# A change to a kernel

A Trainium2 kernel in Tile for eight cores. Each change is traced through the code before it is run; then its result is given, and at the end why.

## The inputs

From the reference program:

~~~python
D_MODEL = 2048
BATCH = 1
SEQ = 256
DEPTH = 2
GRID_W = 64
CTX_LEN = 256
N_MIXERS = 3
HEAD_DIM = 128
N_HEADS = D_MODEL // HEAD_DIM
N_KV_HEADS = 4
GQA_GROUP = N_HEADS // N_KV_HEADS
Q_BLOCK = 128
ROPE_THETA = 10000.0
D_FF = -(-8 * D_MODEL // (3 * 256)) * 256
HYENA_EMB = 33
HYENA_ORDER = 64
HYENA_FAST_DECAY = 0.3
HYENA_SLOW_DECAY = 1.5
HYENA_TARGET = 1e-2
N_MOD = 6
NORM_EPS = 1e-6
F32 = jnp.float32
kernel_name = 'hybrid_hyena_shortconv_gqa_dit_trunk'
_drawn_inputs = setup_float32
def setup_float32(seed: int = 0) -> dict:
    key = jax.random.key(0)
    n_a = len(range(0, DEPTH, N_MIXERS))
    n_b = len(range(1, DEPTH, N_MIXERS))
    n_c = len(range(2, DEPTH, N_MIXERS))
    keys = iter(jax.random.split(key, 40))
    def nrm(shape, scale):
        return jax.random.normal(next(keys), shape, F32) * scale
    d, f = D_MODEL, D_FF
    qkv_cols = (N_HEADS + 2 * N_KV_HEADS) * HEAD_DIM
    return {
        'x': nrm((BATCH, SEQ, d), 1.0),
        'c': nrm((BATCH, d), 1.0),
        'ctx': nrm((BATCH, CTX_LEN, d), 1.0),
        'c_ctx': nrm((d,), 1.0),
        'norm1_g': 1.0 + nrm((DEPTH, d), 0.02),
        'norm2_g': 1.0 + nrm((DEPTH, d), 0.02),
        'w_mod': nrm((DEPTH, d, N_MOD * d), 0.5 * d ** -0.5),
        'b_mod': nrm((DEPTH, N_MOD * d), 0.02),
        'ffn_w_gate': nrm((DEPTH, d, f), d ** -0.5),
        'ffn_w_up': nrm((DEPTH, d, f), d ** -0.5),
        'ffn_w_down': nrm((DEPTH, f, d), f ** -0.5),
        'hy_w_in': nrm((n_a, d, 3 * d), d ** -0.5),
        'hy_b_in': nrm((n_a, 3 * d), 0.02),
        'hy_short_w': nrm((n_a, 3, 3 * d), 3 ** -0.5),
        'hy_short_b': nrm((n_a, 3 * d), 0.02),
        'hy_f_w1': nrm((n_a, HYENA_EMB, HYENA_ORDER), HYENA_EMB ** -0.5),
        'hy_f_b1': nrm((n_a, HYENA_ORDER), 0.1),
        'hy_f_w2': nrm((n_a, HYENA_ORDER, HYENA_ORDER), HYENA_ORDER ** -0.5),
        'hy_f_b2': nrm((n_a, HYENA_ORDER), 0.1),
        'hy_f_w3': nrm((n_a, HYENA_ORDER, HYENA_ORDER), HYENA_ORDER ** -0.5),
        'hy_f_b3': nrm((n_a, HYENA_ORDER), 0.1),
        'hy_f_w4': nrm((n_a, HYENA_ORDER, 2 * d), 0.01),
        'hy_f_freq': 1.0 + nrm((n_a, HYENA_ORDER), 0.02),
        'hy_skip': nrm((n_a, d), 1.0),
        'hy_w_out': nrm((n_a, d, d), d ** -0.5),
        'hy_b_out': nrm((n_a, d), 0.02),
        'sc_w_in': nrm((n_b, d, 3 * d), d ** -0.5),
        'sc_conv_w': nrm((n_b, 3, d), 3 ** -0.5),
        'sc_w_out': nrm((n_b, d, d), d ** -0.5),
        'at_w_qkv': nrm((n_c, d, qkv_cols), d ** -0.5),
        'at_q_g': 1.0 + nrm((n_c, HEAD_DIM), 0.02),
        'at_k_g': 1.0 + nrm((n_c, HEAD_DIM), 0.02),
        'at_w_o': nrm((n_c, d, d), d ** -0.5),
        'final_g': 1.0 + nrm((d,), 0.02),
    }
def setup_float32(seed=0):
    import zlib
    import numpy as np
    out = dict(_drawn_inputs(seed))
    spreads = {}
    factors = {'norm1_g': 2.882,
     'norm2_g': 6.739,
     'hy_b_in': 3.446,
     'hy_short_b': 3.93,
     'hy_f_b1': 3.921,
     'hy_f_b2': 3.534,
     'hy_f_b3': 2.883,
     'hy_f_freq': 8.0,
     'hy_b_out': 45.847,
     'final_g': 8.09}
    for name, (base, spread) in spreads.items():
        noise = np.random.default_rng([zlib.crc32(name.encode()), seed]).standard_normal(out[name].shape)
        drawn = base * np.exp(spread * noise) if base else spread * noise
        out[name] = jnp.asarray(drawn.astype(out[name].dtype))
    for name, factor in factors.items():
        out[name] = (out[name] * factor).astype(out[name].dtype)
    return out
def setup_inputs():
    return {k: jnp.asarray(v).astype(jnp.bfloat16) for k, v in setup_float32(0).items()}
~~~

## The kernel

This version passes the check below.

~~~python
import math
import ml_dtypes
import numpy as np
import concourse.bass as bass
import concourse.tile as tile
from concourse import mybir
BF = mybir.dt.bfloat16
F32 = mybir.dt.float32
I32 = mybir.dt.int32
ACT = mybir.ActivationFunctionType
ALU = mybir.AluOpType
AX = mybir.AxisListType
ALL = ("core_a", "core_b", "hbm")
D = 2048
T = 256
FS = 704
EPS = 1e-6
GROUP = [list(range(8))]
V_BMOD, V_N1, V_N2, V_BIN, V_SW, V_SB, V_SKIP, V_BOUT, V_SCW, V_FG = (
    0, 12, 14, 16, 19, 28, 31, 32, 33, 36)
NV = 37
def input_shard_spec():
    return {
        "x": (None, None, ALL),
        "norm1_g": (None, ALL),
        "norm2_g": (None, ALL),
        "ffn_w_gate": (None, None, ALL),
        "ffn_w_up": (None, None, ALL),
        "ffn_w_down": (None, ALL, None),
        "hy_skip": (None, ALL),
        "hy_w_out": (None, None, ALL),
        "hy_b_out": (None, ALL),
        "sc_conv_w": (None, None, ALL),
        "sc_w_out": (None, None, ALL),
        "final_g": (ALL,),
    }
def _consts():
    n = 2 * T
    s = np.arange(T)
    f = np.arange(T)
    ang = 2.0 * np.pi * np.outer(s, f) / n
    C = np.cos(ang)
    S = np.sin(ang)
    S[:, 0] = (-1.0) ** s
    fwd = np.concatenate([C, S], axis=1)
    ic = np.cos(ang.T) * 2.0 / n
    ic[0] = 1.0 / n
    isn = np.sin(ang.T) * 2.0 / n
    isn[0] = ((-1.0) ** s) / n
    inv = np.concatenate([ic, isn], axis=1)
    t = np.linspace(0.0, 1.0, T, dtype=np.float32)[:, None]
    bands = 16
    omega = (2.0 * math.pi * np.arange(T, dtype=np.float32)[:, None] / T).astype(np.float32)
    fb = np.linspace(1e-4, bands - 1, bands, dtype=np.float32)[None, :]
    z = np.concatenate([t, np.cos(fb * omega), -np.sin(fb * omega)], axis=-1).astype(np.float32)
    max_decay = math.log(1e-2) / 0.3
    min_decay = math.log(1e-2) / 1.5
    deltas = np.linspace(min_decay, max_decay, D, dtype=np.float32)
    decay = np.exp(-t * np.abs(deltas)[None, :]).astype(np.float32)
    b = lambda a: np.ascontiguousarray(a).astype(ml_dtypes.bfloat16)
    return dict(fwd=b(fwd), inv=b(inv), zT=np.ascontiguousarray(z.T), decay=b(decay),
                idb=b(np.eye(128)), idf=np.eye(128, dtype=np.float32))
def chunk(t0, n, pieces=None):
    st = n + 2 + (n % 2)
    pieces = pieces or [(t0, n)]
    return dict(t0=t0, n=n, st=st, pieces=pieces, L=2 * st + 2 * len(pieces))
def kernel(tc, ins, outs):
    nc = tc.nc
    with tc.manual_schedule(engines={mybir.EngineType.PE, mybir.EngineType.SP, mybir.EngineType.Pool}):
        _body(tc, nc, ins, outs[0])
def _body(tc, nc, ins, out):
    v_, s_, t_ = nc.vector, nc.scalar, nc.tensor
    cst = {k: nc.inline_tensor(a, name=f"c_{k}") for k, a in _consts().items()}
    pools = []
    def open_pool(cm):
        pools.append(cm)
        return cm.__enter__()
    one = open_pool(tc.sbuf_pool(name="one", bufs=1))
    wk = open_pool(tc.sbuf_pool(name="wk", bufs=2))
    w8p = open_pool(tc.sbuf_pool(name="w8p", bufs=11))
    wgp = open_pool(tc.sbuf_pool(name="wgp", bufs=1))
    pm = open_pool(tc.psum_pool(name="pm", bufs=6))
    px = open_pool(tc.psum_pool(name="px", bufs=2))
    def bank(shape=None, dt=F32):
        return pm.tile(shape or [128, 512], dt, name="mm", tag="mm")
    def misc(shape=None, dt=F32):
        return px.tile(shape or [128, 512], dt, name="ms", tag="ms")
    wdma = []
    def load(dst, src, depth=4):
        i = nc.sync.dma_start(out=dst, in_=src)
        if len(wdma) >= depth:
            tc.add_manual_dep(
                i.ins, wdma[-depth].ins.name,
                mybir.DependencyInfo(mybir.DependencyClass.Sync, mybir.DependencyReason.DATA),
                reason="throttle")
        wdma.append(i)
        return i
    pid = nc.sync.partition_id()
    def cols(ap, k):
        return ap[:, bass.ds(pid * 256 + k * D, 256)] if k is not None else ap[:, bass.ds(pid * 256, 256)]
    c_row = one.tile([16, 128], BF, name="c_row")
    s_.dma_start(out=c_row[:], in_=ins["c"].rearrange("o (k p) -> (o k) p", p=128))
    hA = w8p.tile([128, 4096], BF, name="w8", tag="w8")
    fwd = hA[:, 0:1024].rearrange("p (a f) -> p a f", a=2)
    inv = hA[:, 1024:2048].rearrange("p (a f) -> p a f", a=2)
    s_.dma_start(out=fwd, in_=cst["fwd"].rearrange("(a p) f -> p a f", p=128))
    idb = one.tile([128, 128], BF, name="idb")
    s_.dma_start(out=idb[:], in_=cst["idb"][:, :])
    vr0 = one.tile([16, 256], BF, name="vr0")
    s_.dma_start(out=vr0[V_N1:V_N1 + 2, :], in_=ins["norm1_g"][:, :])
    s_.dma_start(out=vr0[V_N2:V_N2 + 2, :], in_=ins["norm2_g"][:, :])
    hB = w8p.tile([128, 4096], BF, name="w8", tag="w8")
    x_tm = hB[:, 2048:2560].rearrange("p (a c) -> p a c", a=2)
    s_.dma_start(out=x_tm, in_=ins["x"].rearrange("o (t p) c -> p (o t) c", p=128))
    vrow = one.tile([NV - 16, 256], BF, name="vrow")
    def slot():
        return w8p.tile([128, 4096], BF, name="w8", tag="w8")
    wm, w_in, w_out, w_gu, w_dn = {}, {}, {}, {}, {}
    def load_cols(dst, src, k):
        v = dst[:].rearrange("p (kt c) -> p kt c", c=256)
        s2 = src.rearrange("(kt p) c -> p kt c", p=128)
        for h in range(4):
            sl = s2[:, 4 * h:4 * h + 4, :]
            load(v[:, 4 * h:4 * h + 4, :], sl if k is None else sl[:, :, bass.ds(pid * 256 + k * D, 256)])
        return v
    def load_mod(l, k):
        wm[l, k] = load_cols(slot(), ins["w_mod"][l], k)
    def load_in(l, k):
        w_in[l, k] = load_cols(slot(), ins["hy_w_in" if l == 0 else "sc_w_in"][0], k)
    def load_out(l):
        w_out[l] = load_cols(slot(), ins["hy_w_out" if l == 0 else "sc_w_out"][0], None)
    def load_gu(l):
        g = ins["ffn_w_gate"][l].rearrange("(kt p) c -> p kt c", p=128)
        u = ins["ffn_w_up"][l].rearrange("(kt p) c -> p kt c", p=128)
        tl = []
        for gi, (c0, w, step) in enumerate(((0, 320, 4), (320, 384, 4))):
            t = wgp.tile([128, 16, 2 * w], BF, name=f"gu{gi}", tag=f"gu{gi}")
            for h in range(0, 16, step):
                hs = slice(h, h + step)
                load(t[:, hs, 0:w], g[:, hs, c0:c0 + w])
                load(t[:, hs, w:2 * w], u[:, hs, c0:c0 + w])
            tl.append(t)
        w_gu[l] = tl
    def load_dn(l):
        src = ins["ffn_w_down"][l]
        tl = []
        for m in range(3):
            w = slot()[:].rearrange("p (a c) -> p a c", a=2)
            tl.append(w)
            for a in range(2):
                kt = 2 * m + a
                if kt < 5:
                    r0 = kt * 128 if kt < 2 else kt * 128 + 64
                    for hh in range(2):
                        cs = slice(hh * 1024, hh * 1024 + 1024)
                        load(w[:, a, cs], src[r0:r0 + 128, cs])
                else:
                    load(w[64:128, a, :], src[256:320, :])
        w_dn[l] = tl
    hC = slot()
    v_.memset(hC[:, 0:2], 0.0)
    decay = hA[:, 2048:2560].rearrange("p (a f) -> p a f", a=2)
    fw4 = hA[0:64, 2560:3072].rearrange("p (a f) -> p a f", a=2)
    kf = hA[:, 3072:3584].rearrange("p (a f) -> p a f", a=2)
    kb = hA[:, 3584:4096].rearrange("p (a f) -> p a f", a=2)
    nkb = hB[:, 2560:3072].rearrange("p (a f) -> p a f", a=2)
    KA = hB[:, 0:1024].rearrange("p (a f) -> p a f", a=2)
    KB = hB[:, 1024:2048].rearrange("p (a f) -> p a f", a=2)
    hyM = hB[:, 2048:4096].rearrange("p (a b f) -> p a b f", a=2, b=4)
    hyu = hC[:, 0:1536].rearrange("p (a f) -> p a f", a=6)
    hyvx = hC[:, 1536:2048].rearrange("p (a f) -> p a f", a=2)
    hyuT = hC[:, 2048:2560].rearrange("p (a f) -> p a f", a=2)
    hd = [hC[0:64, 2560:3072].bitcast(F32), hC[0:64, 3072:3584].bitcast(F32)]
    zT = hC[0:33, 3584:4096].bitcast(F32)
    g_ = nc.gpsimd
    fw1 = one.tile([33, 64], BF, name="fw1")
    g_.dma_start(out=fw1[:], in_=ins["hy_f_w1"][0])
    g_.dma_start(out=zT, in_=cst["zT"][:, :])
    fv_row = one.tile([4, 64], BF, name="fv_row")
    fw23 = one.tile([64, 2, 64], BF, name="fw23")
    for i, nm in enumerate(("hy_f_b1", "hy_f_b2", "hy_f_b3", "hy_f_freq")):
        (s_ if i % 2 else g_).dma_start(out=fv_row[i:i + 1, :], in_=ins[nm][:, :])
    g_.dma_start(out=fw23[:, 0, :], in_=ins["hy_f_w2"][0])
    g_.dma_start(out=fw23[:, 1, :], in_=ins["hy_f_w3"][0])
    idf = one.tile([128, 128], F32, name="idf")
    def vr(i, n):
        return vrow[i - 16:i - 16 + n, :]
    s_.dma_start(out=vr(V_SKIP, 1), in_=ins["hy_skip"][:, :])
    s_.dma_start(out=vr(V_BOUT, 1), in_=ins["hy_b_out"][:, :])
    s_.dma_start(out=vr(V_SCW, 3), in_=ins["sc_conv_w"][0])
    s_.dma_start(out=vr(V_FG, 1), in_=ins["final_g"].rearrange("(o c) -> o c", o=1))
    load_mod(0, 1)
    nc.sync.dma_start(out=vr0[V_BMOD:V_BMOD + 12, :], in_=cols(ins["b_mod"].rearrange("l (k c) -> (l k) c", c=D), None))
    load_mod(0, 0)
    nc.sync.dma_start(out=vr(V_BIN, 3), in_=cols(ins["hy_b_in"].rearrange("o (k c) -> (o k) c", c=D), None))
    nc.sync.dma_start(out=vr(V_SW, 9), in_=cols(ins["hy_short_w"].rearrange("o j (k c) -> (o j k) c", c=D), None))
    nc.sync.dma_start(out=vr(V_SB, 3), in_=cols(ins["hy_short_b"].rearrange("o (k c) -> (o k) c", c=D), None))
    nc.sync.dma_start(
        out=fw4, in_=ins["hy_f_w4"][0].rearrange("h (b c) -> h b c", c=D)[:, :, bass.ds(pid * 256, 256)])
    nc.sync.dma_start(out=decay, in_=cst["decay"].rearrange("(a p) c -> p a c", p=128)[:, :, bass.ds(pid * 256, 256)])
    load_in(0, 2)
    load_in(0, 1)
    load_in(0, 0)
    load(inv, cst["inv"].rearrange("(a p) f -> p a f", p=128))
    load_mod(0, 2)
    load_mod(0, 4)
    load_mod(0, 3)
    load_out(0)
    load_gu(0)
    load_mod(0, 5)
    load_dn(0)
    for k in (1, 0, 2):
        load_mod(1, k)
    load_in(1, 2)
    load_in(1, 1)
    load_mod(1, 4)
    load_in(1, 0)
    load_mod(1, 3)
    load_out(1)
    load_mod(1, 5)
    load_gu(1)
    load_dn(1)
    v_.tensor_copy(idf[:], idb[:])
    ones_b = one.tile([128, 1], BF, name="ones_b")
    v_.memset(ones_b[:], 1.0)
    ones_f = one.tile([128, 128], F32, name="ones_f")
    v_.memset(ones_f[:], math.sqrt(D))
    sc = one.tile([128, 16], BF, name="sc")
    p = misc([128, 1024], BF)
    t_.transpose(p[:, 0:16], c_row[:], idb[0:16, 0:16])
    s_.activation(sc[:], p[:, 0:16], ACT.Silu)
    xs = one.tile([128, 2, 256], F32, name="xs")
    for j in range(2):
        p = misc([128, 1024], BF)
        for tt in range(2):
            t_.transpose(p[:, tt * 128:(tt + 1) * 128], x_tm[:, tt, j * 128:(j + 1) * 128], idb[:])
        v_.tensor_copy(xs[:, j, :], p[:, 0:256])
    vc = one.tile([128, 2, NV], F32, name="vc")
    def vcol(idx, j):
        return vc[:, j, idx:idx + 1]
    md = one.tile([128, 2, 12], F32, name="md")
    def mod_mm(l, k):
        w = wm[l, k]
        p = misc()
        for j in range(2):
            for kt in range(16):
                t_.matmul(p[:, j:j + 1], w[:, kt, j * 128:(j + 1) * 128], sc[:, kt:kt + 1],
                          start=kt == 0, stop=kt == 15)
        i = l * 6 + k
        v_.tensor_tensor(md[:, :, i:i + 1], p[:, 0:2].unsqueeze(2), vc[:, :, V_BMOD + i:V_BMOD + i + 1], ALU.add)
    gg = one.tile([128, 2, 4], F32, name="gg")
    def make_g(i, l, k, vbase):
        m = l * 6 + k
        v_.scalar_tensor_tensor(gg[:, :, i:i + 1], md[:, :, m:m + 1], 1.0, vc[:, :, vbase + l:vbase + l + 1],
                                ALU.add, ALU.mult)
    mdc = lambda l, k: [md[:, j, l * 6 + k:l * 6 + k + 1] for j in range(2)]
    ggc = lambda i: [gg[:, j, i:i + 1] for j in range(2)]
    CH_IN = chunk(0, 256, [(0, 128), (128, 128)])
    CH0 = [chunk(0, 129, [(0, 128), (128, 1)]), chunk(129, 127)]
    CH1 = [chunk(0, 128), chunk(128, 128)]
    XL = 272
    buf_a = one.tile([128, 2, 8 * XL], BF, name="buf_a")
    buf_b = one.tile([128, 2, 8 * 260], BF, name="buf_b")
    r_in = buf_a[:].rearrange("p c f -> p (c f)")[:, 0:8 * 520].rearrange("p (r f) -> p r f", r=8)
    buf_c = one.tile([128, 2, 8 * XL], BF, name="buf_c")
    r_sh = one.tile([128, 8, 2], BF, name="r_sh")
    r_ya = [buf_a[:, c, :].rearrange("p (r f) -> p r f", r=8) for c in range(2)]
    r_yc = [buf_c[:, c, :].rearrange("p (r f) -> p r f", r=8) for c in range(2)]
    r_yl = [r_ya, r_yc]
    r_z = [buf_b[:, c, :].rearrange("p (r f) -> p r f", r=8) for c in range(2)]
    def gather(cc, i, dst, src):
        inc = cc.remote_dma_broadcast_einops(dst, src, remote_sem=cc.sems[i], repeat="R p f -> S p R f")
        cc.wait_inc(cc.sems[i], inc, acquire=[dst])
    def scatter(cc, i, dst, src):
        inc = cc.remote_dma_broadcast_einops(dst, src, remote_sem=cc.sems[i], rearrange="R p S f -> S p R f")
        cc.wait_inc(cc.sems[i], inc, acquire=[dst])
    def send_x(x, g, sh, ch):
        n, st, t0, L = ch["n"], ch["st"], ch["t0"], ch["L"]
        snd = wk.tile([128, 530], BF, name="snd", tag="snd")
        sq = wk.tile([128, 2, 256], BF, name="sq", tag="sq")
        v_.memset(snd[:, 0:L].rearrange("p (a b) -> p a b", b=2)[:, st:, :], 0.0)
        for j in range(2):
            v_.memset(snd[:, j * st + n:(j + 1) * st], 0.0)
            if sh is not None:
                v_.tensor_copy(snd[:, j * st + n:j * st + n + 1], sh[j])
        for j in range(2):
            s_.activation(sq[:, j, 0:n], x[:, j, t0:t0 + n], ACT.Square)
            v_.tensor_scalar(snd[:, j * st:j * st + n], x[:, j, t0:t0 + n], g[j], None, ALU.mult)
        return snd, sq
    def send_ss(cc, i, dst, snd, sq, ch, L=None):
        st, t0, L = ch["st"], ch["t0"], L or ch["L"]
        for q, (a, m) in enumerate(ch["pieces"]):
            p = misc()
            for j in range(2):
                t_.matmul(p[0:m, 0:1], sq[:, j, a - t0:a - t0 + m], ones_b[:], start=j == 0, stop=j == 1)
            o = 2 * st + 2 * q
            v_.tensor_copy(snd[0:m, o:o + 2].bitcast(F32), p[0:m, 0:1])
        gather(cc, i, dst[:, :, 0:L].bitcast(F32), snd[:, 0:L].bitcast(F32))
    def rstd(ssv, npc):
        rs = wk.tile([128, 2], F32, name="rs", tag="rs")
        v_.tensor_reduce(rs[:, 0:npc], ssv, AX.X, ALU.add)
        h = wk.tile([128, 2], F32, name="rsh", tag="rsh")
        v_.tensor_scalar(h[:, 0:npc], rs[:, 0:npc], D * EPS, 0.5, ALU.add, ALU.mult)
        y = wk.tile([128, 2], F32, name="rsy", tag="rsy")
        v_.tensor_scalar(y[:, 0:npc].bitcast(I32), h[:, 0:npc].bitcast(I32), -0.5, float(0x5F376908 - (1 << 22)),
                         ALU.mult, ALU.add)
        for cst_ in (1.50087896, 1.50000057):
            for q in range(npc):
                v_.scalar_tensor_tensor(rs[:, q:q + 1], y[:, q:q + 1], h[:, q:q + 1], y[:, q:q + 1], ALU.mult, ALU.mult)
            v_.scalar_tensor_tensor(y[:, 0:npc], rs[:, 0:npc], cst_, y[:, 0:npc], ALU.subtract, ALU.mult)
        return y
    def rstd_prep(dst, ch):
        st, L = ch["st"], ch["L"]
        y = rstd(dst[:, :, 2 * st:L].bitcast(F32).rearrange("p r i -> p i r"), len(ch["pieces"]))
        dgs = []
        for q, (a, m) in enumerate(ch["pieces"]):
            dg = wk.tile([128, 128], F32, name="dg", tag=f"dg{q}")
            v_.tensor_scalar(dg[0:m, 0:m], idf[0:m, 0:m], y[0:m, q:q + 1], None, ALU.mult)
            dgs.append(dg)
        return dgs
    def rstd_rows(dgs, ch):
        n = ch["n"]
        rb = wk.tile([128, 256], F32, name="rb", tag="rb")
        p = misc()
        for q, (a, m) in enumerate(ch["pieces"]):
            o = a - ch["t0"]
            t_.matmul(p[:, o:o + m], ones_f[0:m, :], dgs[q][0:m, 0:m], start=True, stop=True)
        v_.tensor_copy(rb[:, 0:n], p[:, 0:n])
        return rb
    def rhs(dst, ch, kt, extra=0):
        R, j, st = kt // 2, kt % 2, ch["st"]
        return dst[:, R, j * st:j * st + ch["n"] + extra]
    F = {}
    def filt_layer(li):
        if li == 0:
            w1f = one.tile([33, 64], F32, name="w1f")
            v_.tensor_copy(w1f[:], fw1[:])
            w23f = one.tile([64, 2, 64], F32, name="w23f")
            v_.tensor_copy(w23f[:], fw23[:])
            fv = one.tile([64, 4], F32, name="fv")
            p = misc([128, 1024], BF)
            t_.transpose(p[0:64, 0:4], fv_row[:], idb[0:4, 0:4])
            v_.tensor_copy(fv[:], p[0:64, 0:4])
            v_.tensor_scalar(fv[:, 3:4], fv[:, 3:4], 1.0 / (2 * math.pi), None, ALU.mult)
            F.update(w1f=w1f, w23f=w23f, fv=fv, cur=zT)
        fv = F["fv"]
        p = misc()
        lhs = F["w1f"][:] if li == 0 else F["w23f"][:, li - 1, :]
        t_.matmul(p[0:64, 0:256], lhs, F["cur"], start=True, stop=True)
        arg = wk.tile([128, 256], F32, name="arg", tag="t1")[0:64, :]
        v_.tensor_scalar(arg, p[0:64, 0:256], fv[:, li:li + 1], fv[:, 3:4], ALU.add, ALU.mult)
        kk = wk.tile([128, 256], F32, name="kk", tag="ca")[0:64, :]
        v_.tensor_scalar(kk, arg, 12582912.0, None, ALU.add)
        v_.scalar_tensor_tensor(kk, kk, 12582912.0, arg, ALU.subtract, ALU.subtract)
        if li < 2:
            s_.activation(hd[li], kk, ACT.Sin, scale=-6.283185)
            F["cur"] = hd[li]
        else:
            F["h"] = one.tile([64, 256], BF, name="h_bf")
            s_.activation(F["h"][:], kk, ACT.Sin, scale=-6.283185)
    def filt_time():
        for tt in range(2):
            p = misc()
            t_.matmul(p[:, 0:512], F["h"][:, tt * 128:(tt + 1) * 128], fw4.rearrange("h b c -> h (b c)"),
                      start=True, stop=True)
            v_.tensor_tensor(kf[:, tt, :], p[:, 0:256], decay[:, tt, :], ALU.mult)
            v_.tensor_tensor(kb[:, tt, :], p[:, 256:512], decay[:, tt, :], ALU.mult)
            if tt == 0:
                nc.gpsimd.memset(kb[0:1, 0, :], 0.0)
            s_.activation(nkb[:, tt, :], kb[:, tt, :], ACT.Copy, scale=-1.0)
    def filt_spec(ft):
        p = misc()
        cs, ss = slice(ft * 128, (ft + 1) * 128), slice(256 + ft * 128, 256 + (ft + 1) * 128)
        for o, sl, kk in ((0, cs, kb), (256, ss, nkb)):
            for tt in range(2):
                t_.matmul(p[:, o:o + 256], fwd[:, tt, sl], kf[:, tt, :], start=tt == 0, stop=False)
            for tt in range(2):
                t_.matmul(p[:, o:o + 256], fwd[:, tt, sl], kk[:, tt, :], start=False, stop=tt == 1)
        s_.activation(KA[:, ft, 0:256], p[:, 0:256], ACT.Copy)
        s_.activation(KA[:, ft, 256:512], p[:, 0:256], ACT.Copy)
        s_.activation(KB[:, ft, 0:256], p[:, 256:512], ACT.Copy)
        s_.activation(KB[:, ft, 256:512], p[:, 256:512], ACT.Copy, scale=-1.0)
        if ft == 0:
            nc.gpsimd.memset(KB[0:1, 0, :], 0.0)
            p = misc()
            for q in range(4):
                t_.matmul(p[0:1, 0:256], fwd[:, q % 2, 256:257], (kf if q < 2 else kb)[:, q % 2, :],
                          start=q == 0, stop=q == 3)
            s_.activation(KA[0:1, 0, 256:512], p[0:1, 0:256], ACT.Copy)
    def in_tile(l, dst, ch, k, j, extra):
        p = bank()
        n = ch["n"]
        for kt in range(16):
            t_.matmul(p[:, 0:n + extra], w_in[l, k][:, kt, j * 128:(j + 1) * 128],
                      rhs(dst, ch, kt, extra), start=kt == 0, stop=kt == 15)
        return p
    H = {}
    def hy_evac(p, k, j, rb):
        u = H["u"]
        bias = wk.tile([128, 2], F32, name="hbias", tag="hbias")
        v_.tensor_tensor(bias[:, 0:1], p[:, 256:257], vcol(V_BIN + k, j), ALU.add)
        hf = wk.tile([128, 258], F32, name="hf", tag="hf")
        v_.tensor_scalar(hf[:, 0:258:257], bias[:, 0:1].to_broadcast([128, 2]), -1.0, None, ALU.mult)
        v_.scalar_tensor_tensor(bias[:, 1:2], bias[:, 0:1], wsum[:, j, k:k + 1], vcol(V_SB + k, j), ALU.mult, ALU.add)
        v_.tensor_tensor(hf[:, 1:257], p[:, 0:256], rb[:], ALU.mult)
        a = wk.tile([128, 256], F32, name="ca", tag="ca")
        s_.activation(a[:], hf[:, 0:256], ACT.Identity, bias=bias[:, 1:2], scale=vcol(V_SW + k, j))
        b = wk.tile([128, 256], F32, name="cb", tag="cb")
        v_.scalar_tensor_tensor(b[:], hf[:, 1:257], vcol(V_SW + 3 + k, j), a[:], ALU.mult, ALU.add)
        v_.scalar_tensor_tensor(u[:, k * 2 + j, :], hf[:, 2:258], vcol(V_SW + 6 + k, j), b[:], ALU.mult, ALU.add)
        if k == 1:
            v_.tensor_tensor(H["vx"][:, j, :], u[:, 4 + j, :], u[:, 2 + j, :], ALU.mult)
    def hy_T(j):
        pt = misc([128, 1024], BF)
        for tt in range(2):
            t_.transpose(pt[:, tt * 128:(tt + 1) * 128], H["vx"][:, j, tt * 128:(tt + 1) * 128], idb[:])
        s_.activation(H["uT"][:, :, j * 128:(j + 1) * 128],
                      pt[:, 0:256].rearrange("p (a b) -> p a b", b=128), ACT.Copy)
    def hy_F(ft):
        M, uT = H["M"], H["uT"]
        p = bank()
        for tt in range(2):
            t_.matmul(p[:, 0:256], fwd[:, tt, ft * 128:(ft + 1) * 128], uT[:, tt, :], start=tt == 0, stop=tt == 1)
        for tt in range(2):
            t_.matmul(p[:, 256:512], fwd[:, tt, 256 + ft * 128:256 + (ft + 1) * 128], uT[:, tt, :],
                      start=tt == 0, stop=tt == 1)
        v_.tensor_tensor(M[:, ft, 0:2, :].rearrange("p a c -> p (a c)"), p[:], KA[:, ft, :], ALU.mult)
        v_.tensor_tensor(M[:, ft, 2:4, :].rearrange("p a c -> p (a c)"), p[:], KB[:, ft, :], ALU.mult)
    def hy_inv(cc, i, c, ch):
        t0, n = ch["t0"], ch["n"]
        M = H["M"]
        z = wk.tile([128, 260], BF, name="z", tag="z")
        for j in range(2):
            p = bank()
            t_.matmul(p[:, 0:n], dskip[:, j, :], H["vx"][:, j, t0:t0 + n], start=True, stop=False)
            for ft in range(2):
                for q in (0, 3, 1, 2):
                    o = (0 if q in (0, 3) else 256) + t0
                    t_.matmul(p[:, 0:n], M[:, ft, q, j * 128:(j + 1) * 128], inv[:, ft, o:o + n],
                              start=False, stop=ft == 1 and q == 2)
            v_.tensor_tensor(z[:, j * n:(j + 1) * n], p[:, 0:n], H["u"][:, j, t0:t0 + n], ALU.mult)
        gather(cc, i, r_z[c][:, :, 0:2 * n], z[:, 0:2 * n])
    def out_j(l, c, ch, j, g):
        n, t0 = ch["n"], ch["t0"]
        p = bank()
        for kt in range(16):
            R, jj = kt // 2, kt % 2
            t_.matmul(p[:, 0:n], w_out[l][:, kt, j * 128:(j + 1) * 128],
                      r_z[c][:, R, jj * n:(jj + 1) * n], start=kt == 0, stop=kt == 15)
        v_.scalar_tensor_tensor(xs[:, j, t0:t0 + n], p[:, 0:n], g[j], xs[:, j, t0:t0 + n], ALU.mult, ALU.add)
    acts = {}
    def gu_begin(c):
        act = wk.tile([128, 6, 130], BF, name="act", tag="act")
        acts[c] = act
    def gu_mm(l, c, ch, i):
        n, dst = ch["n"], r_yl[l][c]
        e = 1 if c == 0 else 0
        p = bank()
        if i == 2:
            t = w_gu[l][0]
            for kt in range(16):
                t_.matmul(p[0:64, 0:n + e], t[:, kt, 256:320], rhs(dst, ch, kt, e), start=kt == 0, stop=kt == 15)
            for kt in range(16):
                t_.matmul(p[64:128, 0:n + e], t[:, kt, 576:640], rhs(dst, ch, kt, e), start=kt == 0, stop=kt == 15)
        else:
            t, o, w = (w_gu[l][0], i * 128, 320) if i < 2 else (w_gu[l][1], (i - 3) * 128, 384)
            for kt in range(16):
                t_.matmul(p[:, 0:n + e], t[:, kt, o:o + 128], rhs(dst, ch, kt, e), start=kt == 0, stop=kt == 15)
            for kt in range(16):
                t_.matmul(p[:, 256:256 + n + e], t[:, kt, w + o:w + o + 128], rhs(dst, ch, kt, e),
                          start=kt == 0, stop=kt == 15)
        return p
    def gu_evac(l, c, ch, i, p, rb, bias):
        n = ch["n"]
        act = acts[c]
        ai = {0: 0, 1: 1, 2: 5, 3: 2, 4: 3, 5: 4}[i]
        if i != 2:
            if c == 0:
                v_.tensor_copy(bias[:, i, :], p[:].rearrange("p (a b) -> p a b", b=256)[:, :, n])
            pg, pu, sl, so = p[:, 0:n], p[:, 256:256 + n], slice(0, 128), slice(0, 128)
            bg, bu = bias[:, i, 0:1], bias[:, i, 1:2]
        else:
            if c == 0:
                v_.tensor_copy(bias[:, i, 0:1], p[:, n:n + 1])
            sl, so = slice(0, 64), slice(64, 128)
            pg, pu = p[sl, 0:n], p[so, 0:n]
            bg, bu = bias[sl, i, 0:1], bias[so, i, 0:1]
        t1 = wk.tile([128, 130], F32, name="f1", tag="f1")
        v_.tensor_tensor(t1[sl, 0:n], pg, rb[sl, 0:n], ALU.mult)
        sg = wk.tile([128, 130], F32, name="f2", tag="f2")
        s_.activation(sg[so, 0:n], t1[sl, 0:n], ACT.Silu, bias=bg)
        t2 = wk.tile([128, 130], F32, name="f3", tag="f3")
        v_.tensor_tensor(t2[so, 0:n], pu, rb[so, 0:n], ALU.mult)
        v_.scalar_tensor_tensor(act[so, ai, 0:n], t2[so, 0:n], bu, sg[so, 0:n], ALU.add, ALU.mult)
    def dn_ch(cc, i, c, ch, mid=None):
        n, act = ch["n"], acts[c]
        snd = wk.tile([128, 2080], BF, name="dsnd", tag="dsnd")[:].rearrange("p (r f) -> p r f", r=8)
        for r in range(8):
            if mid and r in mid:
                mid[r]()
            p = bank()
            for j in range(2):
                for kt in range(6):
                    ks = slice(64, 128) if kt == 5 else slice(0, 128)
                    t_.matmul(p[:, j * n:(j + 1) * n], w_dn[0][kt // 2][ks, kt % 2, (2 * r + j) * 128:(2 * r + j + 1) * 128],
                              act[ks, kt, 0:n], start=kt == 0, stop=kt == 5)
            if r % 2 == 0:
                s_.activation(snd[:, r, 0:2 * n], p[:, 0:2 * n], ACT.Copy)
            else:
                v_.tensor_copy(snd[:, r, 0:2 * n], p[:, 0:2 * n])
        scatter(cc, i, r_z[c][:, :, 0:2 * n], snd[:, :, 0:2 * n])
    def sum_ch(c, ch, g):
        n, t0 = ch["n"], ch["t0"]
        p = bank()
        for R in range(8):
            t_.matmul(p[:, 0:2 * n], idb[:], r_z[c][:, R, 0:2 * n], start=R == 0, stop=R == 7)
        for j in range(2):
            v_.scalar_tensor_tensor(xs[:, j, t0:t0 + n], p[:, j * n:(j + 1) * n], g[j], xs[:, j, t0:t0 + n],
                                    ALU.mult, ALU.add)
    def dn_tok(cc, i, c, ch, mid=None):
        act = acts[c]
        snd = wk.tile([128, 2080], BF, name="dsnd", tag="dsnd")[:, 0:2048]
        for b in range(4):
            if b == 3 and mid:
                mid()
            p = bank()
            for kt in range(6):
                ks = slice(64, 128) if kt == 5 else slice(0, 128)
                t_.matmul(p[:], act[ks, kt, 0:128], w_dn[1][kt // 2][ks, kt % 2, b * 512:(b + 1) * 512],
                          start=kt == 0, stop=kt == 5)
            s_.activation(snd[:, b * 512:b * 512 + 256], p[:, 0:256], ACT.Copy)
            v_.tensor_copy(snd[:, b * 512 + 256:(b + 1) * 512], p[:, 256:512])
        scatter(cc, i, r_z[c][:, :, 0:256], snd.rearrange("p (r f) -> p r f", r=8))
    def sum_tok(cc, i, c, xt, g2r, fgr):
        p = bank()
        for R in range(8):
            t_.matmul(p[:, 0:256], idb[:], r_z[c][:, R, 0:256], start=R == 0, stop=R == 7)
        t1 = wk.tile([128, 256], F32, name="o1", tag="t1")
        v_.tensor_tensor(t1[:], p[:, 0:256], g2r[:], ALU.mult)
        x2 = wk.tile([128, 256], F32, name="o2", tag="ca")
        v_.tensor_tensor(x2[:], t1[:], xt[:, c, :], ALU.add)
        snd = wk.tile([128, 530], BF, name="snd", tag="snd")
        jk = wk.tile([128, 256], F32, name="jk", tag="cb")
        s_.activation(jk[:], x2[:], ACT.Square, accum_out=snd[:, 256:258].bitcast(F32))
        v_.tensor_tensor(snd[:, 0:256], x2[:], fgr[:], ALU.mult)
        return lambda: gather(cc, i, r_ya[c][:, :, 0:258].bitcast(F32), snd[:, 0:258].bitcast(F32))
    def final_tok(c):
        dst = r_ya[c]
        y = rstd(dst[:, :, 256:258].bitcast(F32).rearrange("p r i -> p i r"), 1)
        o = buf_c[:, c, 0:2048]
        ov, sv = o.rearrange("p (r f) -> p r f", r=8), dst[:, :, 0:256]
        na = 0 if c == 0 else 2
        if na:
            s_.activation(ov[:, 8 - na:8, :], sv[:, 8 - na:8, :], ACT.Copy, scale=y[:, 0:1])
        for lo, hi, eng in ((0, 4, nc.sync), (4, 8, nc.scalar)):
            hi2 = min(hi, 8 - na)
            v_.tensor_scalar(ov[:, lo:hi2, :], sv[:, lo:hi2, :], y[:, 0:1], None, ALU.mult)
            eng.dma_start(out=out[0, c * 128:(c + 1) * 128, lo * 256:hi * 256], in_=o[:, lo * 256:hi * 256])
    def short_evac(p, k, j, c, ch, rb, q, gb, bias, xv):
        n, t0 = ch["n"], ch["t0"]
        b = bias[:, 2 * k + j, :]
        if c == 0:
            v_.tensor_copy(b, p[:, n:n + 1])
        t1 = wk.tile([128, 130], F32, name="si", tag="si")
        v_.tensor_tensor(t1[:, 0:n], p[:, 0:n], rb[:, 0:n], ALU.mult)
        if k == 2:
            s_.activation(xv[:, 0:n], t1[:, 0:n], ACT.Identity, bias=b)
        elif k == 1:
            v_.scalar_tensor_tensor(q[:, j, 1 + t0:1 + t0 + n], t1[:, 0:n], b, xv[:, 0:n], ALU.add, ALU.mult)
        else:
            s_.activation(gb[:, j, t0:t0 + n], t1[:, 0:n], ACT.Identity, bias=b)
    def short_zj(z, j, ch, q, gb):
        n, t0 = ch["n"], ch["t0"]
        a = wk.tile([128, 130], F32, name="sa", tag="sa")
        s_.activation(a[:, 0:n], q[:, j, t0:t0 + n], ACT.Copy, scale=vcol(V_SCW, j))
        b = wk.tile([128, 130], F32, name="sb2", tag="sb2")
        v_.scalar_tensor_tensor(b[:, 0:n], q[:, j, t0 + 1:t0 + 1 + n], vcol(V_SCW + 1, j), a[:, 0:n], ALU.mult, ALU.add)
        a2 = wk.tile([128, 130], F32, name="sa2", tag="sa")
        v_.scalar_tensor_tensor(a2[:, 0:n], q[:, j, t0 + 2:t0 + 2 + n], vcol(V_SCW + 2, j), b[:, 0:n], ALU.mult, ALU.add)
        v_.tensor_tensor(z[:, j * n:(j + 1) * n], a2[:, 0:n], gb[:, j, t0:t0 + n], ALU.mult)
    sq_in = wk.tile([128, 2, 256], BF, name="sq", tag="sq")
    s_.activation(sq_in[:], xs[:], ACT.Square)
    def vec_prep():
        for j in range(2):
            p = misc([128, 1024], BF)
            t_.transpose(p[:, 0:NV - 16], vrow[:, j * 128:(j + 1) * 128], idb[0:NV - 16, 0:NV - 16])
            v_.tensor_copy(vc[:, j, 16:NV], p[:, 0:NV - 16])
        v_.tensor_tensor(wsum[:], vc[:, :, V_SW:V_SW + 3], vc[:, :, V_SW + 3:V_SW + 6], ALU.add)
        v_.tensor_tensor(wsum[:], wsum[:], vc[:, :, V_SW + 6:V_SW + 9], ALU.add)
        for j in range(2):
            v_.tensor_scalar(dskip[:, j, :], idb[:], vcol(V_SKIP, j), None, ALU.mult)
    def warm(k):
        p = misc()
        for _ in range(k):
            t_.matmul(p[:].rearrange("p (a b) -> p a b", a=4), idb[:], idb[:].unsqueeze(1).to_broadcast([128, 4, 128]),
                      start=True, stop=True)
    wsum = one.tile([128, 2, 3], F32, name="wsum")
    dskip = one.tile([128, 2, 128], BF, name="dskip")
    gbo = one.tile([128, 2], F32, name="gbo")
    H["u"] = u = hyu
    H["vx"] = hyvx
    H["uT"] = hyuT
    H["M"] = hyM
    fb = [one.tile([128, 6, 2], F32, name=f"fb{l}") for l in range(2)]
    for j in range(2):
        p = misc([128, 1024], BF)
        t_.transpose(p[:, 0:16], vr0[:, j * 128:(j + 1) * 128], idb[0:16, 0:16])
        v_.tensor_copy(vc[:, j, 0:16], p[:, 0:16])
    mod_mm(0, 1)
    make_g(0, 0, 1, V_N1)
    with tc.collective(replica_groups=GROUP, sems=7, shared_outs=[buf_a[:], buf_b[:], r_sh[:]]) as cc:
        n, st = 256, CH_IN["st"]
        snd = wk.tile([128, 530], BF, name="snd", tag="snd")
        for j in range(2):
            v_.memset(snd[:, j * st + n:(j + 1) * st], 0.0)
            v_.tensor_scalar(snd[:, j * st:j * st + n], xs[:, j, :], ggc(0)[j], None, ALU.mult)
        send_ss(cc, 0, r_in, snd, sq_in, CH_IN)
        filt_layer(0)
        mod_mm(0, 0)
        ssh = wk.tile([128, 2], BF, name="ssh", tag="ssh")
        v_.tensor_copy(ssh[:], md[:, :, 0:1].rearrange("p j o -> p (j o)"))
        gather(cc, 6, r_sh[:], ssh[:])
        nc.gpsimd.tensor_copy(r_in[:, :, 0:2 * st].rearrange("p r (j n) -> p r j n", j=2)[:, :, :, n], r_sh[:])
        vec_prep()
        warm(3)
        filt_layer(1)
        warm(4)
        dgs = rstd_prep(r_in, CH_IN)
        p0 = in_tile(0, r_in, CH_IN, 2, 0, 1)
        p1 = in_tile(0, r_in, CH_IN, 2, 1, 1)
        rb = rstd_rows(dgs, CH_IN)
        hy_evac(p0, 2, 0, rb)
        hy_evac(p1, 2, 1, rb)
        filt_layer(2)
        p0 = in_tile(0, r_in, CH_IN, 1, 0, 1)
        hy_evac(p0, 1, 0, rb)
        p1 = in_tile(0, r_in, CH_IN, 1, 1, 1)
        filt_time()
        hy_evac(p1, 1, 1, rb)
        p0 = in_tile(0, r_in, CH_IN, 0, 0, 1)
        hy_T(0)
        hy_T(1)
        filt_spec(0)
        filt_spec(1)
        hy_evac(p0, 0, 0, rb)
        mod_mm(0, 2)
        hy_F(0)
        hy_F(1)
        p1 = in_tile(0, r_in, CH_IN, 0, 1, 1)
        hy_evac(p1, 0, 1, rb)
        for j in range(2):
            v_.tensor_tensor(gbo[:, j:j + 1], mdc(0, 2)[j], vcol(V_BOUT, j), ALU.mult)
            s_.activation(xs[:, j, :], xs[:, j, :], ACT.Identity, bias=gbo[:, j:j + 1])
        hy_inv(cc, 2, 0, CH0[0])
        hy_inv(cc, 3, 1, CH0[1])
        mod_mm(0, 4)
        make_g(1, 0, 4, V_N2)
        warm(3)
        mod_mm(0, 3)
        warm(4)
        def outs_and_send(cc, l, CH, i0, gi, g1, sh, fill=None):
            out_j(l, 0, CH[0], 0, g1)
            out_j(l, 0, CH[0], 1, g1)
            s0 = send_x(xs, gi, sh, CH[0])
            if fill:
                warm(4)
                send_ss(cc, i0, r_yl[l][0], *s0, CH[0])
                fill()
                out_j(l, 1, CH[1], 0, g1)
            else:
                out_j(l, 1, CH[1], 0, g1)
                send_ss(cc, i0, r_yl[l][0], *s0, CH[0])
            out_j(l, 1, CH[1], 1, g1)
            s1 = send_x(xs, gi, None, CH[1])
            warm(4)
            send_ss(cc, i0 + 1, r_yl[l][1], *s1, CH[1])
            warm(6)
        rbk = {}
        def gu_phase(l, CH, pairs):
            rbs, pend = rbk.setdefault(l, ([None, None], [[], []]))
            for c, i in pairs:
                if i == 0:
                    pend[c] = [rstd_prep(r_yl[l][c], CH[c])]
                    gu_begin(c)
                p = gu_mm(l, c, CH[c], i)
                if i == 0:
                    pend[c].append(p)
                    continue
                if i == 1:
                    rbs[c] = rstd_rows(pend[c][0], CH[c])
                    gu_evac(l, c, CH[c], 0, pend[c][1], rbs[c], fb[l])
                gu_evac(l, c, CH[c], i, p, rbs[c], fb[l])
        outs_and_send(cc, 0, CH0, 4, ggc(1), mdc(0, 2), mdc(0, 3))
        gu_phase(0, CH0, [(0, 0)])
    with tc.collective(replica_groups=GROUP, sems=8, shared_outs=[buf_b[:], buf_c[:]]) as cc:
        gu_phase(0, CH0, [(0, 1), (1, 0), (1, 1), (0, 2), (1, 2), (0, 3), (0, 4), (0, 5), (1, 3)])
        dn_ch(cc, 0, 0, CH0[0])
        gu_phase(0, CH0, [(1, 4)])
        mod_mm(0, 5)
        gu_phase(0, CH0, [(1, 5)])
        mod_mm(1, 1)
        make_g(2, 1, 1, V_N1)
        x0s = []
        def mid():
            sum_ch(0, CH0[0], mdc(0, 5))
            x0s.append(send_x(xs, ggc(2), mdc(1, 0), CH0[0]))
        def mid2():
            send_ss(cc, 2, r_yc[0], *x0s[0], CH0[0])
        dn_ch(cc, 1, 1, CH0[1], {1: lambda: mod_mm(1, 0), 2: mid, 4: mid2})
        q = one.tile([128, 768], F32, name="q", tag="uq")[:, 0:516].rearrange("p (j n) -> p j n", j=2)
        v_.memset(q[:, :, 0:1], 0.0)
        v_.memset(q[:, :, 257:258], 0.0)
        gb = one.tile([128, 2, 256], F32, name="gb", tag="mgb")
        sbias = one.tile([128, 6, 1], F32, name="sbias")
        def short_chunk(c, hooks):
            ch = CH0[c]
            z = wk.tile([128, 260], BF, name="z", tag="z")
            dgs = rstd_prep(r_yc[c], ch)
            for j in range(2):
                xv = wk.tile([128, 130], F32, name="xv", tag="xv")
                ps = []
                for k in (2, 1, 0):
                    ps.append(in_tile(1, r_yc[c], ch, k, j, 1 - c))
                    if (j, k) in hooks:
                        hooks[j, k]()
                if j == 0:
                    rb = rstd_rows(dgs, ch)
                for k, p in zip((2, 1, 0), ps):
                    short_evac(p, k, j, c, ch, rb, q, gb, sbias, xv)
                short_zj(z, j, CH1[c], q, gb)
            nn = CH1[c]["n"]
            gather(cc, 4 + c, r_z[c][:, :, 0:2 * nn], z[:, 0:2 * nn])
        x1s = []
        def sum_b():
            sum_ch(1, CH0[1], mdc(0, 5))
            x1s.append(send_x(xs, ggc(2), None, CH0[1]))
        def send_b():
            send_ss(cc, 3, r_yc[1], *x1s[0], CH0[1])
        short_chunk(0, {(1, 2): sum_b, (1, 0): send_b})
        mod_mm(1, 2)
        warm(2)
        mod_mm(1, 4)
        make_g(3, 1, 4, V_N2)
        warm(2)
        mod_mm(1, 3)
        warm(2)
        short_chunk(1, {})
        warm(2)
        rows = []
        def gain_rows():
            mod_mm(1, 5)
            warm(2)
            for r, col in ((0, mdc(1, 5)), (1, [vcol(V_FG, j) for j in range(2)])):
                row = one.tile([128, 256], F32, name=f"row{r}")
                p = misc()
                for j in range(2):
                    dg = wk.tile([128, 128], F32, name="dg", tag=f"dg{j}")
                    v_.tensor_scalar(dg[:], idf[:], col[j], None, ALU.mult)
                    t_.matmul(p[:, j * 128:(j + 1) * 128], ones_f[:], dg[:], start=True, stop=True)
                v_.tensor_scalar(row[:], p[:, 0:256], 1.0 / math.sqrt(D) if r == 0 else 1.0, None, ALU.mult)
                rows.append(row)
                warm(2)
        outs_and_send(cc, 1, CH1, 6, ggc(3), mdc(1, 2), mdc(1, 3), gain_rows)
        gu_phase(1, CH1, [(0, 0)])
    with tc.collective(replica_groups=GROUP, sems=4, shared_outs=[buf_a[:], buf_b[:]]) as cc:
        gu_phase(1, CH1, [(0, 1), (1, 0), (1, 1), (0, 2), (1, 2)] + [(c, i) for c in range(2) for i in range(3, 6)])
        xt = one.tile([128, 2, 256], F32, name="xt", tag="uq")
        dn_tok(cc, 0, 0, CH1[0])
        for c in range(2):
            p = misc()
            for j in range(2):
                t_.transpose(p[:, j * 128:(j + 1) * 128], xs[:, j, c * 128:(c + 1) * 128], idf[:])
            v_.tensor_copy(xt[:, c, :], p[:, 0:256])
        fin = []
        dn_tok(cc, 1, 1, CH1[1], lambda: fin.append(sum_tok(cc, 2, 0, xt, *rows)))
        fin[0]()
        warm(12)
        sum_tok(cc, 3, 1, xt, *rows)()
        final_tok(0)
        final_tok(1)
    for cm in reversed(pools):
        cm.__exit__(None, None, None)
~~~

## The check

Each version is built for the chip and then run in the instruction-level simulator with its race detector on. The run must end, and the outputs must be finite and agree with the reference within bounds. A version can fail by a data race, a semaphore race, a deadlock, NaN or inf, wrong values, a read of memory that it has not written, or a refusal by the build. The simulator fills memory that was never written with NaN and refuses most reads of bytes that still belong to an earlier tile. Tile gives a tile its slot at its first write; tiles of one tag take their slots in the order in which the code first writes them, while other ready work may be reordered; a deadlock over slots is found when the kernel is built. The race detector takes semaphore waits and drains, with what follows from them, as order. Queue order serves between TensorE's matmuls and transposes, except in the row-tile case below; on another engine it does not order a compute instruction's write after an earlier compute instruction's read, whatever the distance. It also counts as data races, when nothing orders them, two engines on one PSUM bank and 32-partition quadrant, reads included; two matmuls from different row tiles of one tiling mode into one bank and quadrant; and two Pool instructions in which different Q7 cores both read or both write the same 16 partitions, the cores being counted from each operand's start partition. A wait on an engine's compute instruction covers its earlier compute instructions. Most reads of SBUF or PSUM bytes last written under another tensor's name are refused, padding included.

## Change 1, to the kernel above

~~~diff
--- before.py
+++ after.py
@@ -147,6 +147,8 @@
         for m in range(3):
             w = slot()[:].rearrange("p (a c) -> p a c", a=2)
             tl.append(w)
+            if m == 2:
+                v_.memset(w[0:64, 1, :], 0.0)
             for a in range(2):
                 kt = 2 * m + a
                 if kt < 5:
@@ -157,8 +159,9 @@
                 else:
                     load(w[64:128, a, :], src[256:320, :])
         w_dn[l] = tl
-    hC = slot()
+    hC, hD = slot(), slot()
     v_.memset(hC[:, 0:2], 0.0)
+    dconv = hD[:, 0:2304].rearrange("p (a j f) -> p a j f", a=9, j=2)
     decay = hA[:, 2048:2560].rearrange("p (a f) -> p a f", a=2)
     fw4 = hA[0:64, 2560:3072].rearrange("p (a f) -> p a f", a=2)
     kf = hA[:, 3072:3584].rearrange("p (a f) -> p a f", a=2)
@@ -396,20 +399,23 @@
         return p
     H = {}
     def hy_evac(p, k, j, rb):
-        u = H["u"]
         bias = wk.tile([128, 2], F32, name="hbias", tag="hbias")
         v_.tensor_tensor(bias[:, 0:1], p[:, 256:257], vcol(V_BIN + k, j), ALU.add)
-        hf = wk.tile([128, 258], F32, name="hf", tag="hf")
+        hf = wk.tile([128, 258], BF, name="hf", tag="hf")
         v_.tensor_scalar(hf[:, 0:258:257], bias[:, 0:1].to_broadcast([128, 2]), -1.0, None, ALU.mult)
         v_.scalar_tensor_tensor(bias[:, 1:2], bias[:, 0:1], wsum[:, j, k:k + 1], vcol(V_SB + k, j), ALU.mult, ALU.add)
         v_.tensor_tensor(hf[:, 1:257], p[:, 0:256], rb[:], ALU.mult)
-        a = wk.tile([128, 256], F32, name="ca", tag="ca")
-        s_.activation(a[:], hf[:, 0:256], ACT.Identity, bias=bias[:, 1:2], scale=vcol(V_SW + k, j))
-        b = wk.tile([128, 256], F32, name="cb", tag="cb")
-        v_.scalar_tensor_tensor(b[:], hf[:, 1:257], vcol(V_SW + 3 + k, j), a[:], ALU.mult, ALU.add)
-        v_.scalar_tensor_tensor(u[:, k * 2 + j, :], hf[:, 2:258], vcol(V_SW + 6 + k, j), b[:], ALU.mult, ALU.add)
+        return hf, bias
+    def hy_conv(hb, k, j):
+        hf, bias = hb
+        u = H["u"]
+        p = bank()
+        for tap in range(3):
+            t_.matmul(p[:, 0:256], dconv[:, tap * 3 + k, j, :], hf[:, tap:tap + 256], start=tap == 0, stop=tap == 2)
         if k == 1:
-            v_.tensor_tensor(H["vx"][:, j, :], u[:, 4 + j, :], u[:, 2 + j, :], ALU.mult)
+            v_.scalar_tensor_tensor(H["vx"][:, j, :], p[:, 0:256], bias[:, 1:2], u[:, 4 + j, :], ALU.add, ALU.mult)
+        else:
+            s_.activation(u[:, k * 2 + j, :], p[:, 0:256], ACT.Identity, bias=bias[:, 1:2])
     def hy_T(j):
         pt = misc([128, 1024], BF)
         for tt in range(2):
@@ -451,6 +457,7 @@
     acts = {}
     def gu_begin(c):
         act = wk.tile([128, 6, 130], BF, name="act", tag="act")
+        v_.memset(act[0:64, 5, :], 0.0)
         acts[c] = act
     def gu_mm(l, c, ch, i):
         n, dst = ch["n"], r_yl[l][c]
@@ -501,9 +508,8 @@
             p = bank()
             for j in range(2):
                 for kt in range(6):
-                    ks = slice(64, 128) if kt == 5 else slice(0, 128)
-                    t_.matmul(p[:, j * n:(j + 1) * n], w_dn[0][kt // 2][ks, kt % 2, (2 * r + j) * 128:(2 * r + j + 1) * 128],
-                              act[ks, kt, 0:n], start=kt == 0, stop=kt == 5)
+                    t_.matmul(p[:, j * n:(j + 1) * n], w_dn[0][kt // 2][:, kt % 2, (2 * r + j) * 128:(2 * r + j + 1) * 128],
+                              act[:, kt, 0:n], start=kt == 0, stop=kt == 5)
             if r % 2 == 0:
                 s_.activation(snd[:, r, 0:2 * n], p[:, 0:2 * n], ACT.Copy)
             else:
@@ -525,8 +531,7 @@
                 mid()
             p = bank()
             for kt in range(6):
-                ks = slice(64, 128) if kt == 5 else slice(0, 128)
-                t_.matmul(p[:], act[ks, kt, 0:128], w_dn[1][kt // 2][ks, kt % 2, b * 512:(b + 1) * 512],
+                t_.matmul(p[:], act[:, kt, 0:128], w_dn[1][kt // 2][:, kt % 2, b * 512:(b + 1) * 512],
                           start=kt == 0, stop=kt == 5)
             s_.activation(snd[:, b * 512:b * 512 + 256], p[:, 0:256], ACT.Copy)
             v_.tensor_copy(snd[:, b * 512 + 256:(b + 1) * 512], p[:, 256:512])
@@ -587,8 +592,12 @@
             v_.tensor_copy(vc[:, j, 16:NV], p[:, 0:NV - 16])
         v_.tensor_tensor(wsum[:], vc[:, :, V_SW:V_SW + 3], vc[:, :, V_SW + 3:V_SW + 6], ALU.add)
         v_.tensor_tensor(wsum[:], wsum[:], vc[:, :, V_SW + 6:V_SW + 9], ALU.add)
-        for j in range(2):
-            v_.tensor_scalar(dskip[:, j, :], idb[:], vcol(V_SKIP, j), None, ALU.mult)
+        for k in (2, 1, 0):
+            for tap in range(3):
+                for j in range(2):
+                    nc.gpsimd.tensor_scalar(dconv[:, tap * 3 + k, j, :], idb[:], vcol(V_SW + tap * 3 + k, j), None, ALU.mult)
+        for j in range(2):
+            nc.gpsimd.tensor_scalar(dskip[:, j, :], idb[:], vcol(V_SKIP, j), None, ALU.mult)
     def warm(k):
         p = misc()
         for _ in range(k):
@@ -622,32 +631,35 @@
         gather(cc, 6, r_sh[:], ssh[:])
         nc.gpsimd.tensor_copy(r_in[:, :, 0:2 * st].rearrange("p r (j n) -> p r j n", j=2)[:, :, :, n], r_sh[:])
         vec_prep()
+        filt_layer(1)
+        warm(5)
+        filt_layer(2)
         warm(3)
-        filt_layer(1)
-        warm(4)
         dgs = rstd_prep(r_in, CH_IN)
-        p0 = in_tile(0, r_in, CH_IN, 2, 0, 1)
-        p1 = in_tile(0, r_in, CH_IN, 2, 1, 1)
+        v0 = in_tile(0, r_in, CH_IN, 2, 0, 1)
+        v1 = in_tile(0, r_in, CH_IN, 2, 1, 1)
         rb = rstd_rows(dgs, CH_IN)
-        hy_evac(p0, 2, 0, rb)
-        hy_evac(p1, 2, 1, rb)
-        filt_layer(2)
-        p0 = in_tile(0, r_in, CH_IN, 1, 0, 1)
-        hy_evac(p0, 1, 0, rb)
-        p1 = in_tile(0, r_in, CH_IN, 1, 1, 1)
+        v0 = hy_evac(v0, 2, 0, rb)
+        v1 = hy_evac(v1, 2, 1, rb)
         filt_time()
-        hy_evac(p1, 1, 1, rb)
-        p0 = in_tile(0, r_in, CH_IN, 0, 0, 1)
+        a0 = hy_evac(in_tile(0, r_in, CH_IN, 1, 0, 1), 1, 0, rb)
+        hy_conv(v0, 2, 0)
+        hy_conv(v1, 2, 1)
+        filt_spec(0)
+        a1 = hy_evac(in_tile(0, r_in, CH_IN, 1, 1, 1), 1, 1, rb)
+        hy_conv(a0, 1, 0)
+        filt_spec(1)
+        b0 = hy_evac(in_tile(0, r_in, CH_IN, 0, 0, 1), 0, 0, rb)
         hy_T(0)
+        hy_conv(a1, 1, 1)
+        b1 = hy_evac(in_tile(0, r_in, CH_IN, 0, 1, 1), 0, 1, rb)
         hy_T(1)
-        filt_spec(0)
-        filt_spec(1)
-        hy_evac(p0, 0, 0, rb)
+        hy_conv(b0, 0, 0)
         mod_mm(0, 2)
         hy_F(0)
         hy_F(1)
-        p1 = in_tile(0, r_in, CH_IN, 0, 1, 1)
-        hy_evac(p1, 0, 1, rb)
+        hy_conv(b1, 0, 1)
+        warm(2)
         for j in range(2):
             v_.tensor_tensor(gbo[:, j:j + 1], mdc(0, 2)[j], vcol(V_BOUT, j), ALU.mult)
             s_.activation(xs[:, j, :], xs[:, j, :], ACT.Identity, bias=gbo[:, j:j + 1])
@@ -774,7 +786,7 @@
         fin = []
         dn_tok(cc, 1, 1, CH1[1], lambda: fin.append(sum_tok(cc, 2, 0, xt, *rows)))
         fin[0]()
-        warm(12)
+        warm(8)
         sum_tok(cc, 3, 1, xt, *rows)()
         final_tok(0)
         final_tok(1)
~~~

### Trace

1. Hunks in order.
   - `load_dn`: for `m == 2`, a Vector memset of `w[0:64, 1, :]`, on a tile of tag `w8`.
   - Preamble: `hC, hD = slot(), slot()`; `dconv` is a view of `hD[:, 0:2304]`. Tag `w8`, 11 buffers.
   - `hy_evac`: `hf` becomes bf16 and the function returns `hf, bias`. New `hy_conv`: three matmuls into a `mm` bank, then a Vector or Scalar evacuation to `vx` or `u`.
   - `gu_begin`: memset of `act[0:64, 5, :]`.
   - `dn_ch`, `dn_tok`: `kt == 5` now contracts over all 128 partitions.
   - `vec_prep`: 18 Pool `tensor_scalar` into `dconv`; the two for `dskip` move from Vector to Pool.
   - Collective 1: the hyena order is rewritten around `hy_conv`; `warm` counts change.
   - End: `warm(12)` becomes `warm(8)`.

2. The `load_dn` memset. For `m = 2`, `a = 0` gives kt 4, loaded over 128 partitions; `a = 1` gives kt 5, loaded into `w[64:128, 1, :]`. The memset covers rows 0 to 63 of the same half, so all 4096 columns of the tile are written. The two writes are disjoint, and Tile tracks both before the matmul.

3. `act[0:64, 5, :]`. `gu_evac` at `i == 2` writes `act[64:128, 5, 0:n]`, since `so = slice(64, 128)` and `ai` is 5. The memset supplies the other half under the same tile name. Zero times zero adds nothing to the kt 5 product, so no NaN enters the 128-row contraction.

4. Legality of the Pool operands. `idb` and `dconv` are SBUF; the scalar `vcol(...)` is a column of `vc`, also SBUF. The Trainium skill's PSUM page bars GpSimd from PSUM, and none is touched. Each instruction starts at partition 0 for output and input, so every core reads and writes its own 16 partitions. `vc[:, j, 16:NV]` is written by Vector earlier in `vec_prep`. `V_SW + tap * 3 + k` spans 19 to 27, inside the nine short-conv rows.

5. Size of `dconv`: 9 x 2 x 128 = 2304 elements, inside 4096. The index `tap * 3 + k` matches the old scales `V_SW + k`, `V_SW + 3 + k`, `V_SW + 6 + k`. The lhsT is diagonal, so `lhsT.T @ rhs` scales each channel, and `hf[:, tap:tap + 256]` is the shifted window: taps 0, 1, 2 read 0 to 255, 1 to 256, 2 to 257. The arithmetic matches the removed lines, and only `hf` is rounded to bf16.

6. Do the `hf` and `hbias` tags, with 2 buffers, stall? v0 and v1 take both. a0 is the third, and waits for `hy_conv(v0, 2, 0)` to finish. On TensorE that conv follows only a0's `in_tile` and `filt_time`, neither of which needs a0's `hf`. a1 likewise waits for v1's conv, b0 for a0's, b1 for a1's, each issued earlier on TensorE. No cycle there.

7. Which write gives `hD` its slot? Every use of `hD` goes through `dconv`. Its only writes are the `nc.gpsimd.tensor_scalar(dconv[...])` lines in `vec_prep`. The preamble line `v_.memset(hC[:, 0:2], 0.0)` touches `hC` alone; nothing similar touches `hD`. A slot is given at first write, and tiles of a tag are first written in code order. The question is how many `w8` tiles the code writes before `vec_prep`.

8. Order of first writes in tag `w8`: hA 1, hB 2, hC 3, mod(0,1) 4, mod(0,0) 5, in(0,2) 6, in(0,1) 7, in(0,0) 8, mod(0,2) 9, mod(0,4) 10, mod(0,3) 11, out(0) 12, mod(0,5) 13, dn(0) 14 to 16, mod(1,1), mod(1,0), mod(1,2) 17 to 19, in(1,2), in(1,1) 20 and 21, mod(1,4) 22, in(1,0) 23, mod(1,3) 24, out(1) 25, mod(1,5) 26, dn(1) 27 to 29. All those `load_*` calls stand in the preamble, before the collective that calls `vec_prep()`. So `hD` is number 30, despite its early `slot()` call.

9. For number 30 to have a slot among 11, 19 of the earlier 29 tiles must have been released. Which can be released before `dconv` exists? The first `hy_conv(v0, 2, 0)` reads `dconv`, and TensorE is under `manual_schedule`, so its later instructions stay behind that one.
   - mod(0,1): `mod_mm(0, 1)` runs before. Releasable.
   - mod(0,0): `mod_mm(0, 0)` runs before. Releasable.
   - in(0,2): read by the two `in_tile(..., 2, ...)` calls before. Releasable.
   - in(0,1): `in_tile(0, r_in, CH_IN, 1, 1, 1)` comes after the conv. Held.
   - in(0,0), mod(0,2), mod(0,4), mod(0,3), out(0): readers all after. Held.
   - hA: `fwd` is read by `filt_spec` and `hy_F` after. hB and hC: `KA`, `hyM`, `hyu` used after. Held.

10. Run the slots. Tiles 1 to 11 fill the pool. Three releases admit tiles 12, 13 and 14: out(0), mod(0,5) and the first dn(0) tile. Tile 15 needs a fourth release, which needs TensorE past `hy_conv(v0, 2, 0)`. That matmul needs the Pool writes to `dconv`, those need a slot for `hD`, and `hD` stands behind tiles 15 to 29. The circle closes: 15 waits for the conv, the conv for 30, and 30 for 15.

11. Can reordering break the circle? Other ready work may move, but first writes of one tag may not pass each other, and SP and Pool are also manual. `hA` and `hB` escape this since their first DMAs are written at the top, and `hC` through its memset. No printed line writes `hD` before the loads.

12. Remaining places. The `warm` counts only alter identity matmuls in `misc` tiles. `hy_T(0)` follows `hy_conv(a0, 1, 0)`, which writes `vx` for j 0, and `hy_T(1)` follows the conv of a1, so reads have writers.

13. Weighing: arithmetic, legality and the new zero rows all hold. The late first write of `hD` makes a slot cycle on every schedule, met when the kernel is built, before any value is computed. The forecast is a deadlock over the `w8` slots.

Verdict before the run: it deadlocks (chance of passing: 4 in 100).

### Result

The version deadlocked.

~~~text
concourse.bass_interp.DeadlockException: Deadlock detected!
Tile act_2621 (needed by I-2622, InstMemset from kernel.py::460) is waiting for a slot of tag 'act' (without tag= or offset=, a tile's tag is its name) of pool 'wk' (bufs=2); all of that tag's slots are held by act_1082, act_1185.
Tile snd_1853 (needed by I-1855, InstMemset from kernel.py::284) is waiting for a slot of tag 'snd' (without tag= or offset=, a tile's tag is its name) of pool 'wk' (bufs=2); all of that tag's slots are held by snd_1039, snd_982.
Tile hbias_617 (needed by I-618, InstTensorTensor from kernel.py::403) is waiting for a slot of tag 'hbias' (without tag= or offset=, a tile's tag is its name) of pool 'wk' (bufs=2); all of that tag's slots are held by hbias_577, hbias_583.
Tile w8_227 (needed by I-228, InstDMACopy from kernel.py::90) is waiting for a slot of tag 'w8' (without tag= or offset=, a tile's tag is its name) of pool 'w8p' (bufs=11); all of that tag's slots are held by w8_118, w8_125, w8_128, w8_168, w8_173, w8_179, w8_184, w8_189, w8_194, w8_217, w8_222.
If the tiles on a line above must be live at the same time, raise bufs= for their tag or give some of them another tag.
Core 0, ins I-229, InstDMACopy from kernel.py::90 deadlocked waiting for instruction I-228, InstDMACopy from kernel.py::90 to start in instruction I-229
Core 0, ins I-230, InstDMACopy from kernel.py::90 deadlocked waiting for instruction I-229, InstDMACopy from kernel.py::90 to start in instruction I-230
Core 0, ins I-233, InstMemset from kernel.py::151 deadlocked waiting for instruction I-228, InstDMACopy from kernel.py::90 to start in instruction I-233
Core 0, ins I-236, InstDMACopy from kernel.py::90 deadlocked waiting for instruction I-230, InstDMACopy from kernels/kernel.p
~~~

## Trying a fix

Steps 7 to 10 hold the fault. w8_227 is tile 15, dn(0)'s second, and I-228 its first DMA. The eleven holders are hA, hB, hC and tiles 7 to 14, w8_168 to w8_222. The repair must write hD before the loads, as hC's memset does.

~~~diff
--- before.py
+++ after.py
@@ -162,4 +162,5 @@
     hC, hD = slot(), slot()
     v_.memset(hC[:, 0:2], 0.0)
+    v_.memset(hD[:, 0:2], 0.0)
     dconv = hD[:, 0:2304].rearrange("p (a j f) -> p a j f", a=9, j=2)
     decay = hA[:, 2048:2560].rearrange("p (a f) -> p a f", a=2)
~~~

hD becomes tile 4 of tag w8, so vec_prep finds its slot already given. Seven slots stay for weights: they reach mod(0,4), and every weight that TensorE reads before the first hy_conv is among them. Releases then come in load order. The Pool writes overwrite the two zeroed columns, which Tile orders. What remains is a fault that the deadlock hid, such as a race in the new order or the rounding of hf. Chance of passing: 84 in 100.

The patched version passed the check.

The run confirms that writing `hD` first removes the slot deadlock; the patched version was not run on a chip. The patch cures the fault for the check and keeps the change, but mod(0,3) now waits for a release. "must write hD before the loads" is too strong: a tag of its own, where SBUF has room, would do. "Releases then come in load order" is false: mod(1,1) loads after dn(0), but `mod_mm(1, 1)`, its only reader, comes before the second `dn_ch`, the last reader of dn(0). No run tested the other hunks alone.

## Why change 1 failed

The deciding rule is the check's own: a tile gets its slot at its first write, and first writes of one tag keep code order. `slot()` reserves nothing. Before the change `hA` and `hB` were written by DMAs at the top and `hC` by its memset, all ahead of the loads, and no `w8` tile was first written after them.

On a chip. The build stops while the instructions are being ordered, so no program exists and nothing reaches a chip.

The trace in hindsight. The forecast was right, and steps 7 to 10 decided it. On step 6, which found no cycle in the `hf` and `hbias` tags, the message does list `hbias_617` as waiting. That stall was a consequence of the conv that never ran: the patched version keeps both tags at 2 buffers and passes. The zero rows and the Pool operands, which the deadlock left unsettled, passed the check together with the rest of the change.

To carry over. When a change adds a tile of a shared tag, find its first write rather than its `slot()` call, and count the tiles of that tag first written before it. If its slot needs a release that, by data or by a fixed engine order, can come only after the new tile has been written or read, the slots form a cycle.
